# Weight streaming around the expert phase: earlier prefetch of the first runs, half-run loads at chosen points, the split-weight buffer regrouped by parity, and bias placement and down-bias accumulation moved earlier

A Trainium2 kernel in raw Bass, reviewed for correctness before it was run.

## The reference

~~~python
import jax, jax.numpy as jnp
from jax import lax
import numpy as np
D_MODEL = 1024
BATCH = 1
SEQ = 256
DEPTH = 1
HEAD_DIM = 64
N_Q_HEADS = D_MODEL // HEAD_DIM
N_KV_HEADS = N_Q_HEADS // 4
Q_PER_KV = N_Q_HEADS // N_KV_HEADS
ATTN_WIDTH = N_Q_HEADS * HEAD_DIM
KV_WIDTH = N_KV_HEADS * HEAD_DIM
WINDOW = 128
ATTN_BLOCK = 128
ROPE_THETA = 10000.0
CONV_WIDTH = D_MODEL
CONV_KERNEL = 3
N_BRANCH = 2
IN_WIDTH = ATTN_WIDTH + 2 * KV_WIDTH + 3 * CONV_WIDTH + N_BRANCH * D_MODEL
N_EXPERTS = 32
TOP_K = 4
D_FF = D_MODEL
SWIGLU_LIMIT = 7.0
SWIGLU_ALPHA = 1.702
MOE_BLOCK = 128
RMS_EPS = 1e-5
kernel_name = "hybrid_swa_shortconv_moe_block"
def rms_norm(x, g):
    xf = x.astype(jnp.float32)
    y = xf * lax.rsqrt(jnp.mean(xf * xf, axis=-1, keepdims=True) + RMS_EPS)
    return (y * g.astype(jnp.float32)).astype(x.dtype)
def split_points():
    widths = [ATTN_WIDTH, KV_WIDTH, KV_WIDTH, CONV_WIDTH, CONV_WIDTH, CONV_WIDTH, D_MODEL]
    pts, acc = [], 0
    for w in widths:
        acc += w
        pts.append(acc)
    return pts
def apply_rope(t, positions):
    half = HEAD_DIM // 2
    inv_freq = ROPE_THETA ** (-jnp.arange(half, dtype=jnp.float32) / half)
    ang = positions.astype(jnp.float32)[:, None] * inv_freq[None, :]
    cos = jnp.cos(ang)[None, :, None, :]
    sin = jnp.sin(ang)[None, :, None, :]
    t1 = t[..., :half].astype(jnp.float32)
    t2 = t[..., half:].astype(jnp.float32)
    out = jnp.concatenate([t1 * cos - t2 * sin, t2 * cos + t1 * sin], axis=-1)
    return out.astype(t.dtype)
def sliding_window_attention(q, k, v, sinks):
    B, S = q.shape[0], q.shape[1]
    nb = S // ATTN_BLOCK
    qb = q.reshape(B, nb, ATTN_BLOCK, N_KV_HEADS, Q_PER_KV, HEAD_DIM)
    def band(t):
        tp = jnp.pad(t, ((0, 0), (ATTN_BLOCK, 0), (0, 0), (0, 0)))
        tp = tp.reshape(B, nb + 1, ATTN_BLOCK, N_KV_HEADS, HEAD_DIM)
        return jnp.concatenate([tp[:, :-1], tp[:, 1:]], axis=2)
    kb, vb = band(k), band(v)
    scores = jnp.einsum('bnqkgd,bnskd->bnkgqs', qb, kb,
                        preferred_element_type=jnp.float32) * (HEAD_DIM ** -0.5)
    qi = jnp.arange(ATTN_BLOCK)[:, None]
    sj = jnp.arange(2 * ATTN_BLOCK)[None, :]
    dist = qi + ATTN_BLOCK - sj
    key_pos = jnp.arange(nb)[:, None, None] * ATTN_BLOCK - ATTN_BLOCK + sj[None]
    mask = (dist >= 0) & (dist < WINDOW) & (key_pos >= 0)
    scores = jnp.where(mask[None, :, None, None], scores, -jnp.inf)
    sink = sinks.astype(jnp.float32).reshape(N_KV_HEADS, Q_PER_KV)[None, None, :, :, None]
    m = jnp.maximum(scores.max(axis=-1), sink)
    p = jnp.exp(scores - m[..., None])
    denom = p.sum(axis=-1) + jnp.exp(sink - m)
    probs = (p / denom[..., None]).astype(v.dtype)
    out = jnp.einsum('bnkgqs,bnskd->bnqkgd', probs, vb)
    return out.reshape(B, S, ATTN_WIDTH)
def causal_short_conv(u, w):
    S = u.shape[1]
    up = jnp.pad(u, ((0, 0), (CONV_KERNEL - 1, 0), (0, 0)))
    y = w[0] * up[:, 0:S]
    for j in range(1, CONV_KERNEL):
        y = y + w[j] * up[:, j:j + S]
    return y
def moe_ffn(h, w_router, b_router, w_gate, b_gate, w_up, b_up, w_down, b_down):
    B, S, D = h.shape
    T = B * S
    xt = h.reshape(T, D)
    logits = (xt @ w_router).astype(jnp.float32) + b_router.astype(jnp.float32)
    top_logit, top_idx = lax.top_k(logits, TOP_K)
    top_w = jax.nn.softmax(top_logit, axis=-1).astype(h.dtype)
    A = T * TOP_K
    flat_e = top_idx.reshape(A)
    flat_tok = jnp.repeat(jnp.arange(T, dtype=jnp.int32), TOP_K)
    flat_w = top_w.reshape(A)
    order = jnp.argsort(flat_e)
    se, stok, sw = flat_e[order], flat_tok[order], flat_w[order]
    counts = jnp.bincount(flat_e, length=N_EXPERTS)
    padded = (counts + MOE_BLOCK - 1) // MOE_BLOCK * MOE_BLOCK
    start = jnp.cumsum(counts) - counts
    pad_end = jnp.cumsum(padded)
    pad_start = pad_end - padded
    dest = pad_start[se] + jnp.arange(A) - start[se]
    n_blocks = (A + MOE_BLOCK - 1) // MOE_BLOCK + N_EXPERTS
    P = n_blocks * MOE_BLOCK
    buf_tok = jnp.full((P,), T, jnp.int32).at[dest].set(stok)
    buf_w = jnp.zeros((P,), h.dtype).at[dest].set(sw)
    blk_e = jnp.minimum(
        jnp.searchsorted(pad_end, jnp.arange(n_blocks) * MOE_BLOCK, side='right'),
        N_EXPERTS - 1)
    x_pad = jnp.concatenate([xt, jnp.zeros((1, D), xt.dtype)], axis=0)
    xb = x_pad[buf_tok].reshape(n_blocks, MOE_BLOCK, D)
    def expert_block(args):
        xblk, e = args
        g = xblk @ w_gate[e] + b_gate[e]
        u = xblk @ w_up[e] + b_up[e]
        g = jnp.minimum(g, SWIGLU_LIMIT)
        u = jnp.clip(u, -SWIGLU_LIMIT, SWIGLU_LIMIT)
        a = g * jax.nn.sigmoid(SWIGLU_ALPHA * g) * (u + 1.0)
        return a @ w_down[e] + b_down[e]
    yb = lax.map(expert_block, (xb, blk_e))
    y = jnp.zeros((T + 1, D), h.dtype).at[buf_tok].add(yb.reshape(P, D) * buf_w[:, None])
    return y[:T].reshape(B, S, D)
def setup_inputs(seed: int = 0) -> dict:
    key = jax.random.key(seed)
    ks = jax.random.split(key, 20)
    f32 = jnp.float32
    nrm = lambda k, shape, s: jax.random.normal(k, shape, f32) * s
    L = DEPTH
    return {
        "x": nrm(ks[0], (BATCH, SEQ, D_MODEL), 1.0),
        "g_mix": 1.0 + nrm(ks[1], (L, D_MODEL), 0.02),
        "w_in": nrm(ks[2], (L, D_MODEL, IN_WIDTH), D_MODEL ** -0.5),
        "b_in": nrm(ks[3], (L, IN_WIDTH), 0.02),
        "sinks": nrm(ks[4], (L, N_Q_HEADS), 0.5),
        "w_conv": nrm(ks[5], (L, CONV_KERNEL, CONV_WIDTH), CONV_KERNEL ** -0.5),
        "w_attn_o": nrm(ks[6], (L, ATTN_WIDTH, D_MODEL), ATTN_WIDTH ** -0.5),
        "w_conv_o": nrm(ks[7], (L, CONV_WIDTH, D_MODEL), CONV_WIDTH ** -0.5),
        "w_out": nrm(ks[8], (L, D_MODEL, D_MODEL), D_MODEL ** -0.5),
        "g_ffn": 1.0 + nrm(ks[9], (L, D_MODEL), 0.02),
        "w_router": nrm(ks[10], (L, D_MODEL, N_EXPERTS), D_MODEL ** -0.5),
        "b_router": nrm(ks[11], (L, N_EXPERTS), 0.01),
        "w_gate": nrm(ks[12], (L, N_EXPERTS, D_MODEL, D_FF), D_MODEL ** -0.5),
        "b_gate": nrm(ks[13], (L, N_EXPERTS, D_FF), 0.02),
        "w_up": nrm(ks[14], (L, N_EXPERTS, D_MODEL, D_FF), D_MODEL ** -0.5),
        "b_up": nrm(ks[15], (L, N_EXPERTS, D_FF), 0.02),
        "w_down": nrm(ks[16], (L, N_EXPERTS, D_FF, D_MODEL), D_FF ** -0.5),
        "b_down": nrm(ks[17], (L, N_EXPERTS, D_MODEL), 0.02),
        "g_final": 1.0 + nrm(ks[18], (D_MODEL,), 0.02),
    }
def reference(x, g_mix, w_in, b_in, sinks, w_conv, w_attn_o, w_conv_o, w_out, g_ffn,
              w_router, b_router, w_gate, b_gate, w_up, b_up, w_down, b_down, g_final):
    B, S = x.shape[0], x.shape[1]
    positions = jnp.arange(S, dtype=jnp.int32)
    pts = split_points()
    for layer in range(DEPTH):
        h = rms_norm(x, g_mix[layer])
        proj = h @ w_in[layer] + b_in[layer]
        q, k, v, cb, cc, cx, ga, gc = jnp.split(proj, pts, axis=-1)
        q = apply_rope(q.reshape(B, S, N_Q_HEADS, HEAD_DIM), positions)
        k = apply_rope(k.reshape(B, S, N_KV_HEADS, HEAD_DIM), positions)
        v = v.reshape(B, S, N_KV_HEADS, HEAD_DIM)
        y_attn = sliding_window_attention(q, k, v, sinks[layer]) @ w_attn_o[layer]
        y_conv = (cb * causal_short_conv(cc * cx, w_conv[layer])) @ w_conv_o[layer]
        merged = jax.nn.sigmoid(ga) * y_attn + jax.nn.sigmoid(gc) * y_conv
        x = x + merged @ w_out[layer]
        h = rms_norm(x, g_ffn[layer])
        x = x + moe_ffn(h, w_router[layer], b_router[layer], w_gate[layer], b_gate[layer],
                        w_up[layer], b_up[layer], w_down[layer], b_down[layer])
    return rms_norm(x, g_final)
_drawn_inputs = setup_inputs
def setup_inputs(seed=0):
    import zlib
    import numpy as np
    out = dict(_drawn_inputs(seed))
    spreads = {}
    factors = {'sinks': 4.911, 'b_gate': 6.776, 'b_up': 8.0, 'b_down': 6.53, 'g_final': 2.902}
    for name, (base, spread) in spreads.items():
        noise = np.random.default_rng([zlib.crc32(name.encode()), seed]).standard_normal(out[name].shape)
        drawn = base * np.exp(spread * noise) if base else spread * noise
        out[name] = __import__('jax').numpy.asarray(drawn.astype(out[name].dtype))
    for name, factor in factors.items():
        out[name] = (out[name] * factor).astype(out[name].dtype)
    return out
~~~

## The kernel before

This version passed the check below.

Parts that the change does not touch are left out, as marked.

~~~python
from contextlib import ExitStack
import concourse.bass as bass
import numpy as np
from concourse import mybir
F32 = mybir.dt.float32
F32R = mybir.dt.float32r
BF16 = mybir.dt.bfloat16
I32 = mybir.dt.int32
U32 = mybir.dt.uint32
ALU = mybir.AluOpType
ACT = mybir.ActivationFunctionType
AX = mybir.AxisListType
P = 128
D = 1024
KB = D // P
T = 256
TT = T // P
HD = 64
NQ = D // HD
NKV = NQ // 4
NE = 32
TOPK = 4
EPS = 1e-5
LIMIT, ALPHA = 7.0, 1.702
CW = 64
CAP = 64
NJ = T * TOPK // CAP - 1
NK = T // CAP - 1
NEVER = 999.0
MASKED = -3.0e38
PW = 256
BQ = D // 4
NIN = 6 * NKV + 2
NP1 = NIN + 12
RING1 = 3
RUN = 4
RUNS = KB // RUN
RING = 32 // RUN
AREAS = RUN // 2
PHYS = [5, 2, 3, 4, 1, 0, 6, 7]
EARLY = 2
EP = 3 * RUNS
UNROLL = 4
SSQ0 = 2 + 2 * NKV
RSTD0 = 3
WARM = 5
assert EP * UNROLL % RING == 0 and NE % UNROLL == 0
C_ID, C_COL, C_FIRST = 0, 128, 136
C_TRI, C_ONE, C_M0, C_M1 = 136, 264, 392, 520
C_IOTA = 776
C_COS, C_SIN = 840, 1096
C_UP = 1352
C_SEL = 1416
C_W = 1448
def shape_constants():
    c = np.zeros((P, C_W), np.float32)
# ... lines 57 to 72 left out
    c[:, C_SEL:C_SEL + NE] = p[:, None] % NE == np.arange(NE)[None, :]
    return c
class Steps:
    def __init__(self, eng, sem):
# ... lines 77 to 88 left out
def hybrid_block(nc, A, out):
    ctx = ExitStack()
    with ctx:
        def sb(name, shape, dt=F32):
            return ctx.enter_context(nc.sbuf_tensor(name, shape, dt))
        def sem(name):
            return ctx.enter_context(nc.semaphore(name))
# ... lines 96 to 106 left out
        wr = sb("wr", [P, KB, NE])
        bias3 = sb("bias3", [3 * NE, 2, D], BF16)
        pick = sb("pick", [3 * NE, NE], BF16)
        chosen = sb("chosen", [3 * NE, CW], BF16)
# ... lines 111 to 118 left out
        G = sb("G", [P, TT, CW], BF16)
# ... lines 120 to 124 left out
        cnt = sb("cnt", [P, NE])
        novt = sb("novt", [P, 1], I32)
        psum = ctx.enter_context(nc.psum_tensor("psum", [P, 8, 512], F32))
        def slot(s):
            return ring[:, s // AREAS, (s % AREAS) * KB * PW:(s % AREAS + 1) * KB * PW]
        def parts(name, at, shape):
            return nc.alloc_sbuf_tensor_at(name, shape, F32R, offset=at)
        def at_slot(s):
            return ring_at + s * KB * PW * 4
        hH, hL = parts("hH", at_slot(4), [P, KB, T]), parts("hL", at_slot(5), [P, KB, T])
        zH, zL = parts("zH", at_slot(6), [P, KB, T]), parts("zL", at_slot(7), [P, KB, T])
        aH, aL = parts("aH", at_slot(8), [P, KB, T]), parts("aL", at_slot(9), [P, KB, T])
        wH, wL = (parts("wH", at_slot(12), [P, 2, 2, KB, P]),
                  parts("wL", at_slot(14), [P, 2, 2, KB, P]))
        mH, mL = parts("mH", mt_at, [P, KB, T]), parts("mL", normed_at, [P, KB, T])
        ga = mt
        gc = normed.rearrange("p t (k c) -> p (t k) c", c=T)
        kz = slot(3).rearrange("p (g h t) -> p g h t", g=NKV, h=2)
        h2k = h2b.rearrange("p a t (k i) -> p a (t k) i", k=KB)
        kd = kz.rearrange("p g h t -> p (g h) t")
        kcur = kd[:, 2 * NKV - 1, :]
        ph1 = nc.alloc_sbuf_tensor_at("ph1", [P, 3072], F32, offset=ph1_at)
        kT = ph1[:, 0:512].rearrange("p (b t) -> p b t", b=2)
        V = ph1[:, 512:1024].rearrange("p (a c) -> p a c", a=TT)
        vcur = ph1[:, 1024:1152].rearrange("p (a c) -> p a c", a=TT)
        q = ph1[:, 1152:1664].rearrange("p (b t) -> p b t", b=2)
# ... lines 151 to 160 left out
        S = work[:, 256:512]
        xe = work[:, 512:1024].rearrange("p (k c) -> p k c", k=KB)
        gm = work[:, 1024:1536]
        sg = work[:, 1536:2048]
        uc = work[:, 2048:2560]
        act = work[:, 2560:3072]
        act_runs = act.rearrange("p (h i r) -> p h i r", i=P, r=RUN)
        aT = work[:, 3072:3584].rearrange("p (k c) -> p k c", k=KB)
        bdn = normed[0:NE, 0, :]
        bias = ph1[:, 0:2 * BQ].rearrange("p (m c) -> p m c", m=2)
        bcut = nc.alloc_sbuf_tensor_at("bcut", [P, 3, 2, BQ], BF16, offset=ph1_at + 4 * 512)
        ysb = work[:, 3584:4096]
        ysq = work[:, 1024:3072].rearrange("p (b n) -> p b n", b=2 * TT)
# ... lines 174 to 187 left out
        ovn, ovo = work[0:NE, 4372:4373], work[0:NE, 4373:4374]
        ovE, ovK, ovR = (work[0:NE, 4380 + n * NJ:4380 + (n + 1) * NJ] for n in range(3))
        posO = work[:, 4608:4608 + TT * NJ].rearrange("p (t j) -> p t j", t=TT)
        wgtO = work[:, 4608 + 2 * NJ:4608 + 4 * NJ].rearrange("p (t j) -> p t j", t=TT)
        eid = sb("eid", [1, NJ], I32)
        ident, tri, ones = cst[:, C_ID:C_ID + P], cst[:, C_TRI:C_TRI + P], cst[:, C_ONE:C_ONE + P]
        iota = cst[:, C_IOTA:C_IOTA + CW]
        count_up = cst[:, C_UP:C_UP + CW]
        g1T, bT, wcT, g2T = parT[:, 0:8], parT[:, 8:60], parT[:, 60:84], parT[:, 84:92]
        piece_full = [sem(f"piece_full{s}") for s in range(RING1)]
        slot_full = [sem(f"slot_full{s}") for s in range(RING)]
        weights_used = sem("weights_used")
        x_in = [sem(f"x_in{t}") for t in range(TT)]
        par_in, cst_in, rest_in, small_in = sem("par_in"), sem("cst_in"), sem("rest_in"), sem("small_in")
        seed_ready = sem("seed_ready")
        picked, pick_ready = sem("picked"), sem("pick_ready")
        bias_in, bias_cut, bias_rest, bias_out = sem("bias_in"), sem("bias_cut"), sem("bias_rest"), sem("bias_out")
        dve_step, act_step, pool_step = sem("dve_step"), sem("act_step"), sem("pool_step")
        ssq_ready, ms_ready, rstd_ready, normed_ready = (sem("ssq_ready"), sem("ms_ready"), sem("rstd_ready"),
                                                         sem("normed_ready"))
        par_turned, par_ready, x_turned, hT_ready = sem("par_turned"), sem("par_ready"), sem("x_turned"), sem("hT_ready")
        blocks_done = sem("blocks_done")
        wH_ready = sem("wH_ready")
        wL0_ready, wL1_ready = sem("wL0_ready"), sem("wL1_ready")
        hH_ready, zH_ready, zL_ready, aH_ready = sem("hH_ready"), sem("zH_ready"), sem("zL_ready"), sem("aH_ready")
# ... lines 213 to 238 left out
        def pieces(w):
            return w.rearrange("(k p) n -> p k n", p=P)
        w_in, w_ao, w_co, w_o = (pieces(A[n][0]) for n in ("w_in", "w_attn_o", "w_conv_o", "w_out"))
        experts = [A[n].rearrange("l e (p h r) n -> (l e) p h r n", p=P, r=RUN) for n in ("w_up", "w_gate")]
        experts.append(A["w_down"].rearrange("l e (h p r) n -> (l e) p h r n", p=P, r=RUN))
        KCOL, VCOL = D // PW, D // PW + 1
        first = (D + 512) // PW
        CB, CC, CX, GA, GC = (first + 4 * n for n in range(5))
        body_cols = [0, CC, CX, CB, GA, GC]
        def phys(r):
            return PHYS[r]
        block = ctx.enter_context(nc.Block())
        @block.sync
        def _(sp):
            def load1(s, src):
                sp.dma_start(slot(s).rearrange("p (k n) -> p k n", k=KB), src).then_inc(piece_full[s], 16)
            for t in range(TT):
                sp.dma_start(xres[:, t, :], A["x"][0, t * P:(t + 1) * P, :]).then_inc(x_in[t], 16)
            load1(0, w_in[:, :, KCOL * PW:(KCOL + 1) * PW])
            load1(1, w_in[:, :, VCOL * PW:(VCOL + 1) * PW])
            load1(2, w_in[:, :, 0:PW])
            sp.dma_start(cst[:, C_FIRST:C_W], A["constants"][:, C_FIRST:C_W]).then_inc(rest_in, 16)
            sp.dma_start(bv, A["b_in"][0:1, VCOL * PW:(VCOL + 1) * PW].partition_broadcast(P)).then_inc(small_in, 16)
            sp.dma_start(snk[:, :], A["sinks"][0:1, :].partition_broadcast(P)).then_inc(small_in, 16)
            sp.dma_start(gbc[:, :], A["g_ffn"][0:1, :].partition_broadcast(P)).then_inc(small_in, 16)
            sp.dma_start(wr[:, :, :], A["w_router"][0].rearrange("(k p) e -> p k e", p=P)).then_inc(small_in, 16)
            sp.dma_start(brt[:, :], A["b_router"][0:1, :].partition_broadcast(P)).then_inc(small_in, 16)
            def load_run(e, c, r):
                s = phys((c * EP + r) % RING)
                src = experts[r // RUNS][bass.ds(e, 1), :, r % RUNS, :, :]
                sp.dma_start(ring[:, s, :], src.rearrange("a p r n -> p (a r n)")).then_inc(slot_full[s], 16)
            load_run(0, 0, 0)
            def slot_split(n):
                sp.wait_ge(wL0_ready, n + (1 - RING1))
                sp.wait_ge(wL1_ready, n + (1 - RING1))
            ahead = [(0, 1), (0, 2), (0, 3), (0, 4), (0, 5), (1, 0)]
            with sp.Fori(0, NKV - 1) as i:
                for at, (later, c) in enumerate(ahead):
                    slot_split(i * 6 + (3 + at))
                    load1((3 + at) % RING1, w_in[:, :, bass.ds(i * PW + (body_cols[c] + later) * PW, PW)])
            n = NIN - 5
            tail = [w_in[:, :, (body_cols[c] + NKV - 1) * PW:(body_cols[c] + NKV) * PW] for c in range(1, 6)]
            tail += [w[:, :, i * PW:(i + 1) * PW] for i in range(NKV) for w in (w_co, w_ao)]
            tail += [w_o[:, :, i * PW:(i + 1) * PW] for i in range(NKV)]
            for nth, src in enumerate(tail):
                if nth == 5:
                    sp.wait_ge(kz_ready, 5)
                    for m, name in enumerate(("b_up", "b_gate")):
                        sp.dma_start(bias[:, m, :], A[name][0].rearrange("e (q c) -> (e q) c", c=BQ)).then_inc(bias_in, 16)
                slot_split(n)
                load1(n % RING1, src)
                n += 1
                if n == NIN + 5:
                    sp.wait_ge(blocks_done, 2 * NIN)
                    load_run(0, 0, 1)
            sp.wait_ge(bias_rest, 2)
            for part in range(3):
                for quarter in range(4):
                    sp.dma_start(bias3[(2 - part) * NE:(3 - part) * NE, :, quarter * BQ:(quarter + 1) * BQ],
                                 bcut[quarter:P:4, part, :, :]).then_inc(bias_out, 16)
            def load_expert(e, c, wait):
                for r in range(EP):
                    if wait(r, phys((c * EP + r) % RING)):
                        load_run(e, c, r)
            def expert_turn(it, first):
                for c in range(UNROLL):
                    def wait(r, s):
                        p = c * EP + r
                        if first and p < EARLY:
                            return False
                        if not (first and p < RING):
                            sp.wait_ge(weights_used, it * (UNROLL * EP) + (p + 1 - RING))
                        else:
                            for area in range(s * AREAS, (s + 1) * AREAS):
                                if area < RING1:
                                    slot_split(max(n for n in range(NP1) if n % RING1 == area) + RING1)
                                elif area < 8:
                                    sp.wait_ge(blocks_done, 2 * (NIN + 2 * NKV - 1))
                                elif area < 10:
                                    sp.wait_ge(blocks_done, 2 * (NIN + 2 * NKV))
                                else:
                                    sp.wait_ge(blocks_done, 2 * NP1)
                        return True
                    load_expert(it * UNROLL + c, c, wait)
            expert_turn(0, True)
            with sp.Fori(1, NE // UNROLL) as it:
                expert_turn(it, False)
            sp.wait_ge(nov_ready, 1)
            nov = sp.value_load(novt[0:1, 0:1], min_val=0, max_val=NJ)
            with sp.If(nov > 0):
                sp.wait_ge(ov_dve, 3)
                with sp.Fori(0, nov) as j:
                    sp.wait_ge(ysb_ready, j + NE)
                    e = sp.value_load(eid[0:1, bass.ds(j, 1)], min_val=0, max_val=NE - 1)
                    load_expert(e, 0, lambda r, s: True)
            for t in range(TT):
                sp.wait_ge(out_ready[t], 1)
                sp.dma_start(out[0, t * P:(t + 1) * P, :], normed[:, t, :]).then_inc(out_done, 16)
            sp.wait_ge(out_done, 16 * TT)
        @block.tensor
        def _(pe):
            def bank(b, lo=0, n=512):
                return psum[:, b, lo:lo + n]
            def project_T(b, n, par, src, between=None):
                high, low = src
                for m in range(2):
                    if m and between is not None:
                        between()
                    pe.wait_ge(wH_ready, n * 2 + (m + 1))
                    for k in range(KB):
                        for x in (low, high):
                            pe.matmul(bank(b, m * T, T), wH[:, par, m, k, :], x[:, k, :], start=(k == 0 and x is low),
                                      stop=False)
                    pe.wait_ge((wL0_ready, wL1_ready)[m], n + 1)
                    for k in range(KB):
                        mm = pe.matmul(bank(b, m * T, T), wL[:, par, m, k, :], high[:, k, :], start=False, stop=(k == KB - 1))
                    mm.then_inc(blocks_done, 1)
            def project(b, n, par, src, between=None, late=None):
                high, low = src
                pe.wait_ge(wH_ready, n * 2 + 2)
                def block(t, ks):
# ... lines 360 to 372 left out
                for t in range(TT):
                    if t and between is not None:
                        between()
                    mm = block(t, range(KB) if late is None else range(KB - 2, KB))
                mm.then_inc(blocks_done, 2)
            def turn_normed(done):
                for t in range(TT):
                    pe.wait_ge(normed_ready, t + 1)
                    for k in range(KB):
                        tr = pe.transpose(bank(3 + k // 2, (k % 2) * T + t * P, P), normed[:, t, k * P:(k + 1) * P], ident)
                        if t == TT - 1 and k % 2:
                            tr.then_inc(done, 1)
            def project_first(banks, src):
                high, low = src
                for k in range(KB):
# ... lines 388 to 393 left out
                for m in range(2):
                    pe.wait_ge((wL0_ready, wL1_ready)[m], 1)
                    for k in range(KB):
                        mm = pe.matmul(bank(banks[m], 0, T), wL[:, 0, m, k, :], high[:, k, :], start=False, stop=(k == KB - 1))
                    mm.then_inc(blocks_done, 1)
            pe.wait_ge(kz_ready, 1)
            for n in range(WARM):
# ... lines 401 to 408 left out
            with pe.Fori(0, NKV) as i:
                project_T(2, i * 6 + 2, 0, (hH, hL))
                project_T(0, i * 6 + 3, 1, (hH, hL))
                def scores():
# ... lines 413 to 419 left out
                    for m in range(2):
                        for h in range(2):
                            a = slice(64 * h, 64 * h + 64)
                            mm = pe.matmul(bank(4 + h, m * T, T), q[a, m, P:2 * P], kcur[a, :], start=True,
                                           stop=True, tile_position=(64 * h, 0))
                    mm.then_inc(scores_ready, 1)
                project_T(1, i * 6 + 4, 0, (hH, hL), scores)
                pe.wait_ge(raw_ready, i + 2)
# ... lines 428 to 445 left out
                for kb in range(2):
                    for h in range(2):
                        mm = pe.matmul(o[64 * h:64 * h + 64, :, 1, :], vcur[:, kb, :],
                                       pT[:, 4 + 4 * h + kb:4 + 4 * h + kb + 3:2, :], start=(kb == 0), stop=(kb == 1),
                                       tile_position=(0, 64 * h))
                mm.then_inc(o_ready, 1)
                pe.wait_ge(z_ready, i + 1)
                pe.wait_ge(gates_ready, i * 2 + 2)
            n = NIN
            for i in range(NKV):
                for src in ((zH, zL), (aH, aL)):
                    if n >= NIN + 3:
                        pe.wait_ge(branch_read, n - NIN - 2)
                    if i == 0 and src[0] is zH:
                        pe.wait_ge(zL_ready, NKV)
# ... lines 461 to 473 left out
            def route(i):
# ... lines 475 to 479 left out
                if i == NKV - 1:
                    mm.then_inc(logits_ready, 1)
            pe.wait_ge(merged_ready, NKV - 1)
            for i in range(NKV):
                if i == 3:
                    pe.wait_ge(x1_ready, 1)
                project((n % 3, 5 if i == 0 else n % 3), n, n % 2, (mH, mL), None if i == 0 else lambda: turn_x1(i - 1),
                        (lambda: pe.wait_ge(merged_ready, NKV)) if i == 0 else None)
                n += 1
                if i >= 1:
# ... lines 490 to 492 left out
            for n in range(WARM):
                pe.matmul(bank(2), ident, cst[:, 0:512], start=True, stop=True)
            pe.wait_ge(M_ready, 1)
            one16, tr16 = tri16[:, P:2 * P], tri16[:, 0:P]
            pe.matmul(bank(7, 64, NE), tr16, Mb[:, 0, :], start=True, stop=True)
            pe.matmul(bank(7, 96, NE), one16, Mb[:, 0, :], start=True, stop=False)
            pe.matmul(bank(7, 96, NE), tr16, Mb[:, 1, :], start=False, stop=True)
            pe.matmul(bank(7, 128, NE), one16, Mb[:, 0, :], start=True, stop=False)
            pe.matmul(bank(7, 128, NE), one16, Mb[:, 1, :], start=False, stop=True).then_inc(ranks_ready, 1)
            def gather(nth, between=None):
                pe.wait_ge(G_ready, nth + 1)
                for k in range(KB):
                    if k == KB // 2 and between is not None:
                        between()
                    for t in range(TT):
                        for part in range(3):
                            mm = pe.matmul(bank(6, k * CW, CW), h2b[:, part, t, k * P:(k + 1) * P], G[:, t, :],
                                           start=(t == 0 and part == 0), stop=(t == TT - 1 and part == 2))
                mm.then_inc(gathered, 1)
            def spread_r(nth, b=7):
                pe.wait_ge(Gr_ready, nth + 1)
                for t in range(TT):
                    mm = pe.matmul(bank(b, 256, CW), ones, Gr[:, t, :], start=(t == 0), stop=(t == TT - 1))
                mm.then_inc(slot_r_done, 1)
            def wide(b, src, c, first_r, uses, bias_of):
                if bias_of is not None:
                    for h in range(2):
                        pe.matmul(psum[64 * h:64 * h + 64, b, :], chosen[:, :], bias3[:, bias_of, h * 512:(h + 1) * 512],
                                  start=True, stop=False, tile_position=(0, 64 * h))
                for r in range(first_r, first_r + RUNS):
                    s = phys((c * EP + r) % RING)
                    pe.wait_ge(slot_full[s], uses(c * EP + r))
                    w = ring[:, s, :].rearrange("p (k n) -> p k n", k=RUN)
                    for k2 in range(RUN):
                        k = RUN * (r % RUNS) + k2
                        for h in range(2):
                            mm = pe.matmul(psum[64 * h:64 * h + 64, b, :], src[:, k, :], w[:, k2, h * 512:(h + 1) * 512],
                                           start=(bias_of is None and k == 0), stop=(k == KB - 1),
                                           tile_position=(0, 64 * h))
                    mm.then_inc(weights_used, 1)
            def scatter(nth, chunk, fresh=False):
                pe.wait_ge(ysb_ready, chunk)
                pe.wait_ge(S_ready, chunk)
                for t in range(TT):
                    for h in range(2):
                        pe.matmul(bank(2 * t + h), S[64 * h:64 * h + 64, t * P:(t + 1) * P],
                                  ysb[64 * h:64 * h + 64, :], start=fresh, stop=False, skip_group_check=True,
                                  tile_position=(64 * h, 0)).then_inc(scattered, 1)
            def turn_weights(j):
                pe.wait_ge(Gw_ready, j + 1)
                for t in range(TT):
                    tr = pe.transpose(bank(4, t * P, P), Gw[:, t, :, :].rearrange("p h c -> p (h c)"), ident)
                tr.then_inc(S_turned, 1)
            def turn_act(j):
                pe.wait_ge(act_ready, j + 1)
                for b in range(4):
                    tr = pe.transpose(bank(5, b * P, P), act_runs[:, b // RUN, :, b % RUN], ident)
                tr.then_inc(act_turned, 1)
            def turn_wgt():
# ... lines 552 to 555 left out
            def spread_down_bias():
                pe.wait_ge(bdn_in, 16)
                pe.wait_ge(x1_ready, NKV)
                for t in range(TT):
                    for h in range(2):
                        pe.matmul(bank(2 * t + h), ident, xres[:, t, h * 512:(h + 1) * 512], start=False, stop=False,
                                  skip_group_check=True)
                        pe.matmul(bank(2 * t + h), wT[:, t * P:(t + 1) * P], bdn[:, h * 512:(h + 1) * 512], start=False,
                                  stop=False, skip_group_check=True).then_inc(scattered, 1)
            def at(j, n):
                return isinstance(j, int) and j == n
            def expert(j, c, uses):
                pe.wait_ge(xe_ready, j + 1)
                pe.wait_ge(picked, j + 1)
                if not at(j, 0):
                    pe.wait_ge(S_ready, j)
                wide(4, xe, c, 0, uses, 0)
                if at(j, 0):
                    pe.wait_ge(wT_ready, 1)
                else:
                    pe.wait_ge(ysb_ready, j)
                gather(j + 1)
                spread_r(j + 1)
                wide(5, xe, c, RUNS, uses, 1)
                if not at(j, 0):
                    scatter(j, j, fresh=at(j, 1))
                if at(j, NE - UNROLL + 1):
                    spread_down_bias()
                turn_act(j)
                turn_weights(j)
                pe.wait_ge(aT_ready, j + 1)
                wide(7, aT, c, 2 * RUNS, uses, None)
            pe.wait_ge(low_ready, NKV)
            gather(0, lambda: spread_r(0, 5))
            turn_wgt()
            pe.wait_ge(bias_out, 16 * 12)
            def group(it):
                def uses(p):
                    return it * (16 * UNROLL * EP // RING) + 16 * (p // RING + 1)
                for c in range(UNROLL):
                    expert(it * UNROLL + c, c, uses)
            group(0)
            with pe.Fori(1, NE // UNROLL - 1) as it:
                group(it)
            group(NE // UNROLL - 1)
            scatter(NE, NE)
            pe.wait_ge(nov_ready, 1)
            nov = pe.value_load(novt[0:1, 0:1], min_val=0, max_val=NJ)
            with pe.If(nov > 0):
                pe.wait_ge(xe_ready, NE + 1)
                for t in range(TT):
                    pe.transpose(psum[0:NE, 6, t * P:(t + 1) * P], pos[:, t, 0:NE], ident)
                for t in range(TT):
                    mm = pe.matmul(psum[0:NE, 6, 256:257], Mf[:, t, :], cst[:, C_ONE:C_ONE + 1], start=(t == 0),
                                   stop=(t == TT - 1))
                mm.then_inc(ov_pe, 1)
                pe.wait_ge(ov_dve, 1)
                pe.matmul(psum[0:NE, 6, 300:301], tri[0:NE, 0:NE], ovn, start=True, stop=True).then_inc(ov_pe, 1)
                pe.wait_ge(ov_dve, 2)
                pe.matmul(psum[0:1, 6, 320:320 + NJ], cst[0:NE, C_COL:C_COL + 1], ovE, start=True, stop=True)
                for t in range(TT):
                    pe.matmul(bank(6, 352 + t * NJ, NJ), wT[:, t * P:(t + 1) * P], ovE, start=True, stop=True)
                for t in range(TT):
                    pe.matmul(bank(6, 352 + (2 + t) * NJ, NJ), posT[:, t * P:(t + 1) * P], ovE, start=True, stop=False)
                    mm = pe.matmul(bank(6, 352 + (2 + t) * NJ, NJ), ones[0:NE, :], ovK, start=False, stop=True)
                mm.then_inc(ov_pe, 1)
                with pe.Fori(0, nov) as j:
                    def uses(p):
                        return j * 16 + 16 * (NE * EP // RING + 1)
                    gather(j + (NE + 1))
                    spread_r(j + (NE + 1))
                    pe.wait_ge(xe_ready, j + (NE + 2))
                    pe.wait_ge(picked, j + (NE + 1))
                    wide(4, xe, 0, 0, uses, 0)
                    wide(5, xe, 0, RUNS, uses, 1)
                    turn_act(j + NE)
                    turn_weights(j + NE)
# ... lines 633 to 636 left out
        def _(act_e):
# ... lines 638 to 642 left out
            def square_sums(col):
                for t in range(TT):
                    nc.scalar.activation(normed[:, t, :], xres[:, t, :], ACT.Square,
                                         accum_out=small[:, col + t:col + t + 1]).then_inc(ssq_ready, 1)
            def split_high(n, s, uses, par, fresh=False):
                act_e.wait_ge(piece_full[s], uses)
                for m in range(2):
                    if not fresh:
                        act_e.wait_ge(blocks_done, n * 2 + (m - 3))
                    nc.scalar.copy(wH[:, par, m, :, :],
                                   slot(s).rearrange("p (k n) -> p k n", k=KB)[:, :, m * P:(m + 1) * P],
# ... lines 654 to 669 left out
            split_high(2, 2, 16, 0)
            act_e.wait_ge(blocks_done, 2)
            for b in range(2):
                ins = nc.scalar.activation(raw[:, b, :], psum[:, (7, 1)[b], 0:T], ACT.Identity,
# ... lines 674 to 680 left out
            with act_e.Fori(0, NKV) as i:
                split_high_in_turn(i, 1)
                act_e.wait_ge(blocks_done, i * 12 + 6)
                act_e.wait_ge(rotated, i + 1)
                for b in range(2):
# ... lines 686 to 688 left out
                split_high_in_turn(i, 2)
                act_e.wait_ge(blocks_done, i * 12 + 8)
                for b in range(2):
                    ins = nc.scalar.activation(ccs[:, b, :], psum[:, 0, b * T:(b + 1) * T], ACT.Identity,
# ... lines 693 to 708 left out
                for which, b, col, due in ((ga, 0, GA, 7), (gc, 1, GC, 8)):
                    act_e.wait_ge(blocks_done, i * 12 + 2 * due)
                    for m in range(2):
                        ins = nc.scalar.activation(which[:, bass.ds(i * 2 + m, 1), :].rearrange("p a t -> p (a t)"),
# ... lines 713 to 725 left out
            for n in range(NIN, NIN + 2 * NKV):
                if n in (NIN + 2, NIN + 4):
# ... lines 728 to 730 left out
                    else:
                        act_e.wait_ge(bias_rest, 1)
                    nc.scalar.copy(bcut[:, part, :, :], bias).then_inc(bias_cut, 1)
                if n + 1 < NP1:
                    split_high(n + 1, (n + 1) % RING1, 16 * ((n + 1) // RING1 + 1), (n + 1) % 2)
# ... lines 736 to 757 left out
            split_piece(n + 1)
            act_e.wait_ge(bias_out, 16 * 12)
            for i in range(NKV):
                if i < NKV - 2:
# ... lines 762 to 769 left out
                cut_mid(i)
            act_e.wait_ge(blocks_done, 2 * NP1)
            act_e.dma_start(bdn, A["b_down"][0]).then_inc(bdn_in, 16)
            act_e.dma_start(gbc[:, :], A["g_final"].rearrange("(a d) -> a d", a=1).partition_broadcast(P)).then_inc(gfin_in, 16)
# ... lines 774 to 812 left out
        def _(dve):
# ... lines 814 to 828 left out
            def split_low(n, par):
# ... lines 830 to 832 left out
                v.tensor_tensor(wL[:, p2, 1, :, :], slot(s).rearrange("p (k n) -> p k n", k=KB)[:, :, P:2 * P],
                                wH[:, p2, 1, :, :].bitcast(F32), ALU.subtract).then_inc(wL1_ready, 1)
            def split_low_in_turn(i, c):
                split_low(i * 6 + (2 + c), (2 + c, c % 2))
# ... lines 837 to 858 left out
            rotate(kT)
            dve.wait_ge(blocks_done, 4)
            dve.wait_ge(small_in, 16 * 5)
            v.tensor_tensor(V, psum[:, 6, :].rearrange("p (t c) -> p t c", t=TT), bv.unsqueeze(1).broadcast_to([P, TT, PW]),
# ... lines 863 to 870 left out
            with dve.Fori(0, NKV) as i:
# ... lines 872 to 893 left out
                v.tensor_scalar(small[:, 16:24], small[:, 8:16], -1.0, None, ALU.mult).then_inc(max_ready, 1)
                dve.wait_ge(blocks_done, i * 12 + 10)
                dve.wait_ge(cc_ready, i + 1)
                for b in range(2):
# ... lines 898 to 902 left out
                for tap in range(3):
                    for b in range(2):
                        w = wcT[:, bass.ds(i * 2 + (8 * tap + b), 1)]
                        if tap == 0:
                            ins = v.tensor_scalar(ycv[:, b, :], u[:, b, 0:T], w, None, ALU.mult)
                        else:
                            ins = v.scalar_tensor_tensor(ycv[:, b, :], u[:, b, tap:tap + T], w, ycv[:, b, :], ALU.mult, ALU.add)
                    steps.link(ins)
# ... lines 911 to 914 left out
                v.tensor_tensor(s1, s1, small[:, 44:48].unsqueeze(2).broadcast_to([P, 4, T]), ALU.mult).then_inc(p_ready, 1)
                dve.wait_ge(blocks_done, i * 12 + 12)
                for b in range(2):
                    ins = v.scalar_tensor_tensor(ycv[:, b, :],
# ... lines 919 to 927 left out
                                ALU.subtract).then_inc(bank6_read, 1)
                dve.wait_ge(zL_ready, i + 1)
                steps.end_loop(NKV)
            dve.wait_ge(gates_ready, 2 * NKV)
            n = NIN
            flat = lambda x: x.rearrange("p m t -> p (m t)")
            for i in range(NKV):
                if i:
                    dve.wait_ge(merged_ready, i)
                if i == 1:
                    dve.wait_ge(bias_cut, 1)
                    v.tensor_tensor(bias, bias, bcut[:, 0, :, :], ALU.subtract).then_inc(bias_rest, 1)
                if i == 3:
                    dve.wait_ge(bias_cut, 2)
                    dve.wait_ge(bias_rest, 1)
                    v.tensor_tensor(bcut[:, 2, :, :], bias, bcut[:, 1, :, :], ALU.subtract).then_inc(bias_rest, 1)
                for gate, tmp in ((gc, raw), (ga, swp)):
                    split_low(n + 1, None)
                    dve.wait_ge(blocks_done, 2 * (n + 1))
                    v.tensor_tensor(flat(tmp), psum[:, n % 3, :], flat(gate[:, 2 * i:2 * i + 2, :]), ALU.mult).then_inc(branch_read, 1)
                    n += 1
                dve.wait_ge(branch_read, 2 * (i + 1))
                v.tensor_tensor(raw, raw, swp, ALU.add).then_inc(msum_ready, 1)
                dve.wait_ge(mH_ready, i + 1)
                v.tensor_tensor(mL[:, 2 * i:2 * i + 2, :], raw, mH[:, 2 * i:2 * i + 2, :].bitcast(F32),
# ... lines 953 to 955 left out
            def scale_x1(i):
# ... lines 957 to 959 left out
                for t in range(TT):
                    at = slice(i * PW, (i + 1) * PW)
                    ins = v.tensor_tensor(xg[:, i % 2, t].rearrange("p k i -> p i k"),
                                          xres[:, t, at].rearrange("p (i k) -> p i k", k=KB),
# ... lines 964 to 971 left out
            for i in range(NKV):
                dve.wait_ge(blocks_done, 2 * (n + 1))
                for t in range(TT):
                    xs = xres[:, t, i * PW:(i + 1) * PW]
# ... lines 976 to 1048 left out
            def swiglu(j, used):
                dve.wait_ge(weights_used, used + RUNS)
                v.tensor_scalar(uc, psum[:, 4, :], LIMIT, -LIMIT, ALU.min, ALU.max)
                dve.wait_ge(weights_used, used + 2 * RUNS)
                v.tensor_scalar(gm, psum[:, 5, :], LIMIT, None, ALU.min).then_inc(gmin_ready, 1)
                dve.wait_ge(gmin_ready, j + 1)
# ... lines 1055 to 1136 left out
        def _(pool):
# ... lines 1138 to 1148 left out
            def split_low(n, s, par):
                pool.wait_ge(wH_ready, n * 2 + 1)
                g.tensor_tensor(wL[:, par, 0, :, :], slot(s).rearrange("p (k n) -> p k n", k=KB)[:, :, 0:P],
                                wH[:, par, 0, :, :].bitcast(F32), ALU.subtract).then_inc(wL0_ready, 1)
            for n in range(3):
                split_low(n, n, n % 2)
# ... lines 1155 to 1200 left out
_INS = ["x", "g_mix", "w_in", "b_in", "sinks", "w_conv", "w_attn_o", "w_conv_o", "w_out", "g_ffn", "w_router", "b_router",
        "w_gate", "b_gate", "w_up", "b_up", "w_down", "b_down", "g_final"]
def kernel(**inputs):
# ... lines 1204 to 1209 left out
    for name, a in given.items():
        arrays[f"in_{name}"] = a
        args[name] = nc.dram_tensor(f"in_{name}", a.shape, mybir.dt.from_np(a.dtype), kind="ExternalInput").ap()
    out = nc.dram_tensor("out_0", (1, T, D), F32, kind="ExternalOutput").ap()
# ... lines 1214 to 1217 left out
~~~

## The change

The change aims to keep the weight DMA stream busy across the hand-over from the projections to the experts, and to shorten the tail of the last expert. Four expert runs are now prefetched instead of two. The split weights are laid out by parity, so one ring slot frees a piece earlier, and the bias parts are placed as soon as each is cut. Runs 8, 189 and 191 are loaded as two halves, so that a slot refills after half its readers finish and the last matmuls start on half the data. The down-projection bias moves from the last group to the middle one.

~~~diff
--- before.py
+++ after.py
@@ -37,11 +37,13 @@
 RUNS = KB // RUN
 RING = 32 // RUN
 AREAS = RUN // 2
 PHYS = [5, 2, 3, 4, 1, 0, 6, 7]
-EARLY = 2
+EARLY = 4
 EP = 3 * RUNS
 UNROLL = 4
+MID = NE // UNROLL // 2
+HALVED = (RING, NE * EP - 3, NE * EP - 1)
 SSQ0 = 2 + 2 * NKV
 RSTD0 = 3
 WARM = 5
 assert EP * UNROLL % RING == 0 and NE % UNROLL == 0
@@ -133,10 +135,10 @@
             return ring_at + s * KB * PW * 4
         hH, hL = parts("hH", at_slot(4), [P, KB, T]), parts("hL", at_slot(5), [P, KB, T])
         zH, zL = parts("zH", at_slot(6), [P, KB, T]), parts("zL", at_slot(7), [P, KB, T])
         aH, aL = parts("aH", at_slot(8), [P, KB, T]), parts("aL", at_slot(9), [P, KB, T])
-        wH, wL = (parts("wH", at_slot(12), [P, 2, 2, KB, P]),
-                  parts("wL", at_slot(14), [P, 2, 2, KB, P]))
+        w2 = parts("w2", at_slot(12), [P, 2, 2, 2, KB, P])
+        wH, wL = w2[:, :, 0], w2[:, :, 1]
         mH, mL = parts("mH", mt_at, [P, KB, T]), parts("mL", normed_at, [P, KB, T])
         ga = mt
         gc = normed.rearrange("p t (k c) -> p (t k) c", c=T)
         kz = slot(3).rearrange("p (g h t) -> p g h t", g=NKV, h=2)
@@ -196,8 +198,9 @@
         g1T, bT, wcT, g2T = parT[:, 0:8], parT[:, 8:60], parT[:, 60:84], parT[:, 84:92]
         piece_full = [sem(f"piece_full{s}") for s in range(RING1)]
         slot_full = [sem(f"slot_full{s}") for s in range(RING)]
         weights_used = sem("weights_used")
+        half_full, half_used = sem("half_full"), sem("half_used")
         x_in = [sem(f"x_in{t}") for t in range(TT)]
         par_in, cst_in, rest_in, small_in = sem("par_in"), sem("cst_in"), sem("rest_in"), sem("small_in")
         seed_ready = sem("seed_ready")
         picked, pick_ready = sem("picked"), sem("pick_ready")
@@ -266,8 +269,16 @@
             def load_run(e, c, r):
                 s = phys((c * EP + r) % RING)
                 src = experts[r // RUNS][bass.ds(e, 1), :, r % RUNS, :, :]
                 sp.dma_start(ring[:, s, :], src.rearrange("a p r n -> p (a r n)")).then_inc(slot_full[s], 16)
+            def load_halves(e, c, r, wait):
+                s = phys((c * EP + r) % RING)
+                src = experts[r // RUNS][e:e + 1, :, r % RUNS, :, :]
+                for h, at in enumerate((slice(0, RUN // 2), slice(RUN // 2, RUN))):
+                    wait(h)
+                    sp.dma_start(ring[:, s, h * RUN * D // 2:(h + 1) * RUN * D // 2],
+                                 src[:, :, at, :].rearrange("a p r n -> p (a r n)"),
+                                 ).then_inc((half_full, slot_full[s])[h], 16)
             load_run(0, 0, 0)
             def slot_split(n):
                 sp.wait_ge(wL0_ready, n + (1 - RING1))
                 sp.wait_ge(wL1_ready, n + (1 - RING1))
@@ -275,55 +286,67 @@
             with sp.Fori(0, NKV - 1) as i:
                 for at, (later, c) in enumerate(ahead):
                     slot_split(i * 6 + (3 + at))
                     load1((3 + at) % RING1, w_in[:, :, bass.ds(i * PW + (body_cols[c] + later) * PW, PW)])
+            def place_bias(part):
+                if part < 2:
+                    sp.wait_ge(bias_cut, part + 1)
+                else:
+                    sp.wait_ge(bias_rest, 2)
+                for quarter in range(4):
+                    sp.dma_start(bias3[(2 - part) * NE:(3 - part) * NE, :, quarter * BQ:(quarter + 1) * BQ],
+                                 bcut[quarter:P:4, part, :, :]).then_inc(bias_out, 16)
             n = NIN - 5
             tail = [w_in[:, :, (body_cols[c] + NKV - 1) * PW:(body_cols[c] + NKV) * PW] for c in range(1, 6)]
             tail += [w[:, :, i * PW:(i + 1) * PW] for i in range(NKV) for w in (w_co, w_ao)]
             tail += [w_o[:, :, i * PW:(i + 1) * PW] for i in range(NKV)]
             for nth, src in enumerate(tail):
+                if n == NP1 - 1:
+                    sp.wait_ge(blocks_done, 2 * (NIN + 2 * NKV - 1))
+                    load_run(0, 0, 2)
+                    sp.wait_ge(blocks_done, 2 * (NIN + 2 * NKV))
+                    load_run(0, 0, 3)
                 if nth == 5:
                     sp.wait_ge(kz_ready, 5)
                     for m, name in enumerate(("b_up", "b_gate")):
                         sp.dma_start(bias[:, m, :], A[name][0].rearrange("e (q c) -> (e q) c", c=BQ)).then_inc(bias_in, 16)
                 slot_split(n)
                 load1(n % RING1, src)
                 n += 1
+                if NIN + 2 * NKV < n < NP1:
+                    place_bias(n - NIN - 2 * NKV - 1)
                 if n == NIN + 5:
                     sp.wait_ge(blocks_done, 2 * NIN)
                     load_run(0, 0, 1)
-            sp.wait_ge(bias_rest, 2)
-            for part in range(3):
-                for quarter in range(4):
-                    sp.dma_start(bias3[(2 - part) * NE:(3 - part) * NE, :, quarter * BQ:(quarter + 1) * BQ],
-                                 bcut[quarter:P:4, part, :, :]).then_inc(bias_out, 16)
             def load_expert(e, c, wait):
                 for r in range(EP):
-                    if wait(r, phys((c * EP + r) % RING)):
+                    if isinstance(e, int) and e * EP + r in HALVED:
+                        load_halves(e, c, r, lambda h: wait(r, h))
+                    elif wait(r, phys((c * EP + r) % RING)):
                         load_run(e, c, r)
             def expert_turn(it, first):
                 for c in range(UNROLL):
                     def wait(r, s):
                         p = c * EP + r
+                        if first and p == RING and s == 0:
+                            sp.wait_ge(half_used, 1)
+                            return True
                         if first and p < EARLY:
                             return False
                         if not (first and p < RING):
                             sp.wait_ge(weights_used, it * (UNROLL * EP) + (p + 1 - RING))
                         else:
                             for area in range(s * AREAS, (s + 1) * AREAS):
                                 if area < RING1:
                                     slot_split(max(n for n in range(NP1) if n % RING1 == area) + RING1)
-                                elif area < 8:
-                                    sp.wait_ge(blocks_done, 2 * (NIN + 2 * NKV - 1))
-                                elif area < 10:
-                                    sp.wait_ge(blocks_done, 2 * (NIN + 2 * NKV))
                                 else:
-                                    sp.wait_ge(blocks_done, 2 * NP1)
+                                    sp.wait_ge(blocks_done, 2 * (NP1 - 1 if area < 14 else NP1))
                         return True
                     load_expert(it * UNROLL + c, c, wait)
             expert_turn(0, True)
-            with sp.Fori(1, NE // UNROLL) as it:
+            with sp.Fori(1, NE // UNROLL - 1) as it:
                 expert_turn(it, False)
+            expert_turn(NE // UNROLL - 1, False)
             sp.wait_ge(nov_ready, 1)
             nov = sp.value_load(novt[0:1, 0:1], min_val=0, max_val=NJ)
             with sp.If(nov > 0):
                 sp.wait_ge(ov_dve, 3)
@@ -513,23 +536,31 @@
                 pe.wait_ge(Gr_ready, nth + 1)
                 for t in range(TT):
                     mm = pe.matmul(bank(b, 256, CW), ones, Gr[:, t, :], start=(t == 0), stop=(t == TT - 1))
                 mm.then_inc(slot_r_done, 1)
-            def wide(b, src, c, first_r, uses, bias_of):
+            def wide(b, src, c, first_r, uses, bias_of, run=None):
                 if bias_of is not None:
                     for h in range(2):
                         pe.matmul(psum[64 * h:64 * h + 64, b, :], chosen[:, :], bias3[:, bias_of, h * 512:(h + 1) * 512],
                                   start=True, stop=False, tile_position=(0, 64 * h))
                 for r in range(first_r, first_r + RUNS):
                     s = phys((c * EP + r) % RING)
-                    pe.wait_ge(slot_full[s], uses(c * EP + r))
+                    halved = run is not None and run + r in HALVED
+                    if halved:
+                        pe.wait_ge(half_full, 16 * (HALVED.index(run + r) + 1))
+                    else:
+                        pe.wait_ge(slot_full[s], uses(c * EP + r))
                     w = ring[:, s, :].rearrange("p (k n) -> p k n", k=RUN)
                     for k2 in range(RUN):
+                        if halved and k2 == RUN // 2:
+                            pe.wait_ge(slot_full[s], uses(c * EP + r))
                         k = RUN * (r % RUNS) + k2
                         for h in range(2):
                             mm = pe.matmul(psum[64 * h:64 * h + 64, b, :], src[:, k, :], w[:, k2, h * 512:(h + 1) * 512],
                                            start=(bias_of is None and k == 0), stop=(k == KB - 1),
                                            tile_position=(0, 64 * h))
+                        if run == 0 and r == 0 and k2 == RUN // 2 - 1:
+                            mm.then_inc(half_used, 1)
                     mm.then_inc(weights_used, 1)
             def scatter(nth, chunk, fresh=False):
                 pe.wait_ge(ysb_ready, chunk)
                 pe.wait_ge(S_ready, chunk)
@@ -564,28 +595,29 @@
                                   stop=False, skip_group_check=True).then_inc(scattered, 1)
             def at(j, n):
                 return isinstance(j, int) and j == n
             def expert(j, c, uses):
+                run = j * EP if isinstance(j, int) else None
                 pe.wait_ge(xe_ready, j + 1)
                 pe.wait_ge(picked, j + 1)
                 if not at(j, 0):
                     pe.wait_ge(S_ready, j)
-                wide(4, xe, c, 0, uses, 0)
+                wide(4, xe, c, 0, uses, 0, run)
                 if at(j, 0):
                     pe.wait_ge(wT_ready, 1)
                 else:
                     pe.wait_ge(ysb_ready, j)
                 gather(j + 1)
                 spread_r(j + 1)
-                wide(5, xe, c, RUNS, uses, 1)
+                wide(5, xe, c, RUNS, uses, 1, run)
                 if not at(j, 0):
                     scatter(j, j, fresh=at(j, 1))
-                if at(j, NE - UNROLL + 1):
+                if at(j, MID * UNROLL + 1):
                     spread_down_bias()
                 turn_act(j)
                 turn_weights(j)
                 pe.wait_ge(aT_ready, j + 1)
-                wide(7, aT, c, 2 * RUNS, uses, None)
+                wide(7, aT, c, 2 * RUNS, uses, None, run)
             pe.wait_ge(low_ready, NKV)
             gather(0, lambda: spread_r(0, 5))
             turn_wgt()
             pe.wait_ge(bias_out, 16 * 12)
@@ -594,9 +626,12 @@
                     return it * (16 * UNROLL * EP // RING) + 16 * (p // RING + 1)
                 for c in range(UNROLL):
                     expert(it * UNROLL + c, c, uses)
             group(0)
-            with pe.Fori(1, NE // UNROLL - 1) as it:
+            with pe.Fori(1, MID) as it:
+                group(it)
+            group(MID)
+            with pe.Fori(MID + 1, NE // UNROLL - 1) as it:
                 group(it)
             group(NE // UNROLL - 1)
             scatter(NE, NE)
             pe.wait_ge(nov_ready, 1)
@@ -936,9 +971,9 @@
                     dve.wait_ge(merged_ready, i)
                 if i == 1:
                     dve.wait_ge(bias_cut, 1)
                     v.tensor_tensor(bias, bias, bcut[:, 0, :, :], ALU.subtract).then_inc(bias_rest, 1)
-                if i == 3:
+                if i == 2:
                     dve.wait_ge(bias_cut, 2)
                     dve.wait_ge(bias_rest, 1)
                     v.tensor_tensor(bcut[:, 2, :, :], bias, bcut[:, 1, :, :], ALU.subtract).then_inc(bias_rest, 1)
                 for gate, tmp in ((gc, raw), (ga, swp)):
~~~

## The check

The check is the build for the chip, then a run in the instruction-level simulator with its race detector on. The run must end, and the outputs must be finite and agree with the reference within bounds. The ways it can end:

A. it passes
B. a data race: two accesses to the same memory (SBUF, PSUM or DRAM) that nothing orders, a PSUM bank conflict among them
C. a semaphore race: a wait that different increments can meet, or an increment or clear that is not ordered with a wait and can change what the wait sees
D. deadlock or hang: instructions wait on each other for ever, whether the build finds the cycle, the simulator stops, or the run times out
E. NaN or inf turns up in an output or on the way
F. wrong values: finite, but they differ from the reference by more than the check allows
G. a read of memory that was never written or still holds another tile's data, or an access out of bounds
H. the build refuses the kernel: no space, an operand or instruction that the hardware rules do not allow, or a check of the builder such as low-precision accumulation
I. the chip stops the program with an error

## The review, before the run

Constants used: `NIN`=26, `NP1`=38, `EP`=6, `RING`=8, `MID`=4, `HALVED`=(8, 189, 191).

**Split-weight layout: safe.** `w2` is [P, 2, 2, 2, 8, 128], which is 8192 floats, or areas 12–15. Parity 0 fills areas 12–13 and parity 1 fills 14–15. The stride over `m` is unchanged, so `wH[:, par, m, :, :]` still works. Piece 36 is the last of parity 0, so `2 * (NP1 - 1 if area < 14 else NP1)` frees slot 6 at 74 and slot 7 at 76.

**Early runs: safe.** Run 2 goes to areas 6–7 (`zH`, `zL`), last read by piece 32, and the wait is 66. Run 3 goes to areas 8–9 (`aH`, `aL`), last read by piece 33, and the wait is 68. `EARLY = 4` skips exactly these runs later. Both waits precede the load of piece 37, and blocks up to 33 need only pieces already loaded.

**Bias placement: no cycle found.**
- `place_bias(0..2)` runs after pieces 34, 35 and 36 are loaded.
- Its waits are met by ScalarE's cuts at n=28 and n=30 and by VectorE at i=1 and i=2.
- VectorE at i=2 waits for the cut at n=30, which needs only `bias_rest` 1.
- ScalarE's wait for `bias_out` of 16·12 depends on nothing after piece 36.
- Readers of `bias3` wait for all twelve transfers.

**Group split: safe.** The PE covers groups 0, 1–3, 4, 5–6 and 7. SP covers 0, 1–6 and 7. `spread_down_bias` lands at j=17, after `bdn_in` and `x1_ready`. The total on `scattered` is unchanged. Readers of `scattered` are not shown, but PE order through `weights_used` already covers reuse of `ysb`.

**Run 8: safe.** Its first half overwrites area 10 after `half_used`, incremented after k2=1 of run 0. Its second half waits `weights_used` ≥ 1. The halves match k2 0–1 and 2–3. `slot_full[5]` reaches 32 as `uses(8)` expects, and every `slot_full` total is preserved.

**`half_full`: least trust.** All three first halves increment this one semaphore by 16, and the PE waits for 16, 32 and 48.
- The wait for 16 is sound. Run 189 is issued only after `weights_used` ≥ 7·24 + 21 + 1 − 8 = 182, long after the PE passed run 8.
- Run 191 is p=23, so its first half is issued at `weights_used` ≥ 184, when only runs 0–183 are consumed. The PE tests `half_full` ≥ 32 just before run 189, five runs later.
- SP never waits for run 189's first half to land. Between the two issues it waits only on `weights_used`.
- Both transfers can therefore be in flight on `half_full`, which stands at 16. Eight completions from each would satisfy 32 while part of run 189's first half is missing.

The Trainium skill's page "DMA: Bandwidth & Descriptors" says a transfer's engines finish independently, completion is not FIFO per issuing engine, and each in-flight buffer needs its own semaphore. Issue order on SP does not close the hole. The later `slot_full[0]` wait comes only after k2 0 and 1 have been read.

The surrounding code follows that rule: `x_in[t]`, `piece_full[s]` and `slot_full[s]` are separate, and `small_in` is awaited at its full 16·5 even where `bv` alone is needed. Simulated values may still be right if transfers complete in issue order, but the wait for 32 can be met by increments from either DMA. The remaining doubt is whether the detector treats same-queue completions as ordered.

**Numerics: safe.** Only the accumulation order of the down bias and of the residual `xres` changes. Overflow trips pass `run=None` and a register-held `e`, so they never take the halved path.

Chances: A 0.27, B 0.06, C 0.58, D 0.03, E 0.01, F 0.02, G 0.01, H 0.02, I 0.00.

Forecast: C

## The result

The version failed with a semaphore race.

~~~text
SemaphoreRace: PE (I-4431) waits for semaphore $112 half_full >= 32, which can be met by SP (I-466) (incremented it to 32) and also by SP (I-472) (incremented it to 48): on hardware the wait may pass after either.
~~~

## The repair

A later version passed the same check. Against the failing version:

~~~diff
--- before.py
+++ after.py
@@ -193,19 +193,19 @@
         wgtO = work[:, 4608 + 2 * NJ:4608 + 4 * NJ].rearrange("p (t j) -> p t j", t=TT)
         eid = sb("eid", [1, NJ], I32)
         ident, tri, ones = cst[:, C_ID:C_ID + P], cst[:, C_TRI:C_TRI + P], cst[:, C_ONE:C_ONE + P]
         iota = cst[:, C_IOTA:C_IOTA + CW]
         count_up = cst[:, C_UP:C_UP + CW]
         g1T, bT, wcT, g2T = parT[:, 0:8], parT[:, 8:60], parT[:, 60:84], parT[:, 84:92]
         piece_full = [sem(f"piece_full{s}") for s in range(RING1)]
         slot_full = [sem(f"slot_full{s}") for s in range(RING)]
         weights_used = sem("weights_used")
-        half_full, half_used = sem("half_full"), sem("half_used")
+        half_full, half_used = [sem(f"half_full{p}") for p in HALVED], sem("half_used")
         x_in = [sem(f"x_in{t}") for t in range(TT)]
         par_in, cst_in, rest_in, small_in = sem("par_in"), sem("cst_in"), sem("rest_in"), sem("small_in")
         seed_ready = sem("seed_ready")
         picked, pick_ready = sem("picked"), sem("pick_ready")
         bias_in, bias_cut, bias_rest, bias_out = sem("bias_in"), sem("bias_cut"), sem("bias_rest"), sem("bias_out")
         dve_step, act_step, pool_step = sem("dve_step"), sem("act_step"), sem("pool_step")
         ssq_ready, ms_ready, rstd_ready, normed_ready = (sem("ssq_ready"), sem("ms_ready"), sem("rstd_ready"),
                                                          sem("normed_ready"))
         par_turned, par_ready, x_turned, hT_ready = sem("par_turned"), sem("par_ready"), sem("x_turned"), sem("hT_ready")
@@ -271,19 +271,19 @@
                 src = experts[r // RUNS][bass.ds(e, 1), :, r % RUNS, :, :]
                 sp.dma_start(ring[:, s, :], src.rearrange("a p r n -> p (a r n)")).then_inc(slot_full[s], 16)
             def load_halves(e, c, r, wait):
                 s = phys((c * EP + r) % RING)
                 src = experts[r // RUNS][e:e + 1, :, r % RUNS, :, :]
                 for h, at in enumerate((slice(0, RUN // 2), slice(RUN // 2, RUN))):
                     wait(h)
                     sp.dma_start(ring[:, s, h * RUN * D // 2:(h + 1) * RUN * D // 2],
                                  src[:, :, at, :].rearrange("a p r n -> p (a r n)"),
-                                 ).then_inc((half_full, slot_full[s])[h], 16)
+                                 ).then_inc((half_full[HALVED.index(e * EP + r)], slot_full[s])[h], 16)
             load_run(0, 0, 0)
             def slot_split(n):
                 sp.wait_ge(wL0_ready, n + (1 - RING1))
                 sp.wait_ge(wL1_ready, n + (1 - RING1))
             ahead = [(0, 1), (0, 2), (0, 3), (0, 4), (0, 5), (1, 0)]
             with sp.Fori(0, NKV - 1) as i:
                 for at, (later, c) in enumerate(ahead):
                     slot_split(i * 6 + (3 + at))
                     load1((3 + at) % RING1, w_in[:, :, bass.ds(i * PW + (body_cols[c] + later) * PW, PW)])
@@ -540,19 +540,19 @@
             def wide(b, src, c, first_r, uses, bias_of, run=None):
                 if bias_of is not None:
                     for h in range(2):
                         pe.matmul(psum[64 * h:64 * h + 64, b, :], chosen[:, :], bias3[:, bias_of, h * 512:(h + 1) * 512],
                                   start=True, stop=False, tile_position=(0, 64 * h))
                 for r in range(first_r, first_r + RUNS):
                     s = phys((c * EP + r) % RING)
                     halved = run is not None and run + r in HALVED
                     if halved:
-                        pe.wait_ge(half_full, 16 * (HALVED.index(run + r) + 1))
+                        pe.wait_ge(half_full[HALVED.index(run + r)], 16)
                     else:
                         pe.wait_ge(slot_full[s], uses(c * EP + r))
                     w = ring[:, s, :].rearrange("p (k n) -> p k n", k=RUN)
                     for k2 in range(RUN):
                         if halved and k2 == RUN // 2:
                             pe.wait_ge(slot_full[s], uses(c * EP + r))
                         k = RUN * (r % RUNS) + k2
                         for h in range(2):
                             mm = pe.matmul(psum[64 * h:64 * h + 64, b, :], src[:, k, :], w[:, k2, h * 512:(h + 1) * 512],
~~~

## Why

The fault is one semaphore shared by three transfers. `load_halves` increments by `(half_full, slot_full[s])[h], 16`, so the first half of every run in `HALVED` adds 16 to the single `half_full`. The PE tells them apart only by a running total: `pe.wait_ge(half_full, 16 * (HALVED.index(run + r) + 1))`, which asks for 16, 32 and 48 at runs 8, 189 and 191.

For a wait below the last total, this is sound only if one transfer has finished before the next is issued, or if the PE has passed its wait by then. The figures show this for the first pair and not for the second.

- Runs 189 and 191 belong to expert 31, which is c=3 of the last turn, it=7. Their positions p are 21 and 23.
- The SP wait is `it * (UNROLL * EP) + (p + 1 - RING)`. For run 189 that is 168 + 14 = 182, and for run 191 it is 168 + 16 = 184.
- The wait for 182 lies far beyond run 8, so `half_full` stands at 16 and the PE has passed its first wait.
- The wait for 184 is met once runs 0 to 183 are consumed. The PE tests for 32 only when it reaches run 189, so both first halves can be in flight while that wait is pending.
- Nothing on SP waits for run 189's first half to land before run 191's first half is issued.

Each transfer's 16 increments arrive one engine at a time. From 16, eight engines that have finished both transfers bring the count to 32, while the other eight still owe their part of run 189.

The tool names exactly this: the PE's wait for 32 "can be met by" SP (I-466), which brought the count to 32, and by SP (I-472), which brought it to 48. The code issues, after run 189's first half, a wait and its second half, a wait and run 190, then a wait and run 191's first half. That is six instructions if each wait and each load counts as one, which fits 466 to 472.

The repair makes `half_full` a list, `[sem(f"half_full{p}") for p in HALVED]`. It increments `half_full[HALVED.index(e * EP + r)]` and waits with `pe.wait_ge(half_full[HALVED.index(run + r)], 16)`. Each semaphore now receives one transfer's 16 increments and no others, so 16 means that this half has landed on all engines. That is a cure: the wait now asks for the event it needs. All three edits work together, and the later version passed the same check.

The repair leaves everything else in the change alone: `EARLY = 4`, the `w2` layout, the moved bias placement, the `MID` split and `half_used`. None of them has a part in this fault, and the passing run clears them as far as the check sees.

Making SP wait for `half_full` to reach 32 before it issues run 191's first half would also order the two, at the price of a stall on SP (not run). The evidence does not show whether the simulated values were wrong in the failing version.

## On a chip

It could do harm: by the Trainium skill's page "DMA: Bandwidth & Descriptors", two DMAs in flight on one semaphore can satisfy a count early, and stale data was seen on trn2 from this. By the code, the PE would then multiply k2 0 and 1 of run 189, in the partitions that have not landed, with what slot 0 held before, which is run 181, giving wrong values with no error shown to be raised. It needs some engines to run about two runs ahead of others, and nothing shown says how often that would happen.

## The review in hindsight

The review named the fault and the letter. The deciding step was to put numbers on SP's waits, 182 for run 189 and 184 for run 191, and compare them with the place where the PE tests for 32. That showed that both transfers can be in flight on `half_full`, where reading the increments in issue order would have looked correct.

It also separated the sound wait, 16 at run 8, from the unsound one by the same arithmetic. The doubt it kept, whether the detector treats completions of one issuing queue as ordered, was about the tool rather than the code, and the message settles it for this wait: the increments of these two transfers on `half_full` are not treated as ordered.

## What to carry to other kernels

When several DMAs add to one semaphore and the waits count 16, 32, 48, find for each wait the earliest moment at which the next DMA can be issued. If that moment can come before the waiter has passed and before the earlier transfer has finished, give each transfer in flight its own semaphore and wait for its full 16. Issue order on one engine does not replace this, because the SDMA engines finish independently. Changes that split a load in two or prefetch further ahead deserve this count first.
